# A change to a kernel

A Trainium2 kernel in Tile. Each change is traced through the code before it is run; then its result is given, and at the end why.

## The inputs

From the reference program:

~~~python
D_MODEL = 1024
BATCH = 1
SEQ = 256
DEPTH = 1
PLE_DIM = 256
HEAD_DIM = 64
D_MIX = D_MODEL
SB_HEADS = D_MIX // 2 // HEAD_DIM
RET_HEADS = D_MIX // 2 // HEAD_DIM
SB_WIDTH = SB_HEADS * HEAD_DIM
RET_WIDTH = RET_HEADS * HEAD_DIM
D_IN = 3 * SB_WIDTH + 4 * RET_WIDTH
Q_BLOCK = 128
RET_CHUNK = 128
ROPE_BASE = 10000.0
N_EXPERTS = 32
TOP_K = 4
D_EXPERT = D_MODEL
SWIGLU_LIMIT = 7.0
SWIGLU_ALPHA = 1.702
MOE_BLOCK = 128
EPS = 1e-6
GRID_W = 64
N_Q_HEADS = 8
N_KV_HEADS = 2
Q_PER_KV = N_Q_HEADS // N_KV_HEADS
ATTN_WIDTH = N_Q_HEADS * HEAD_DIM
KV_WIDTH = N_KV_HEADS * HEAD_DIM
ROPE_THETA = 10000.0
AXIAL_DIM = HEAD_DIM // 2
SSD_D_INNER = D_MODEL
SSD_HEADDIM = 64
SSD_HEADS = SSD_D_INNER // SSD_HEADDIM
SSD_GROUPS = 2
SSD_HEADS_PER_GROUP = SSD_HEADS // SSD_GROUPS
SSD_STATE = 128
CONV_K = 5
CHUNK = 128
CONV_CH = SSD_D_INNER + 2 * SSD_GROUPS * SSD_STATE
N_BRANCH = 2
D_FF = ((8 * D_MODEL // 3 + 255) // 256) * 256
D_IN_PROJ = sum(IN_SPLITS)
def setup_inputs(seed=0):
    out = dict(first_inputs(seed))
    for name, value in second_inputs(seed + 1).items():
        if name != "x":
            out[name + "_2"] = value
    return out
def setup_inputs(seed=0):
    import zlib
    import numpy as np
    out = dict(_drawn_inputs(seed))
    spreads = {}
    factors = {'sb_q_gain': 2.984,
     'b_up_gate': 4.549,
     'b_down': 5.169,
     'g_ple_norm': 8.0,
     'q_norm_2': 8.0,
     'k_norm_2': 8.0,
     'conv_b_2': 2.752}
    for name, (base, spread) in spreads.items():
        noise = np.random.default_rng([zlib.crc32(name.encode()), seed]).standard_normal(out[name].shape)
        drawn = base * np.exp(spread * noise) if base else spread * noise
        out[name] = __import__('jax').numpy.asarray(drawn.astype(out[name].dtype))
    for name, factor in factors.items():
        out[name] = (out[name] * factor).astype(out[name].dtype)
    return out
~~~

## The kernel

This version passes the check below. Parts that the changes do not touch are left out, as marked.

~~~python
import math
from contextlib import ExitStack
import numpy as np
import concourse.bass as bass
import concourse.tile as tile
from concourse import mybir
from concourse.masks import make_identity
F32 = mybir.dt.float32
F32R = mybir.dt.float32r
I32 = mybir.dt.int32
AF = mybir.ActivationFunctionType
ALU = mybir.AluOpType
AX = mybir.AxisListType
PSUM = bass.MemoryType.PSUM
P = 128
D = 1024
T = 256
EPS = 1e-6
NEG = -1e30
SLOTS = 64
CAP = 64
G = 4
STEPS1 = dict(qa=5.5, ka=11.36, decays=11, qb=17.5, columns=20, kb=20.15, stick=(12, 0.1), ret0=(22.27, 0.64), ret1=(23.29, 0.5),
              gturn=(27, 0.95), gate=(27, 0.1))
STEPS2 = dict(rows=1.15, constants=1, rope=2, chain1=4.08, chain2=7.06, chain3=11.52, conv2=(6.1, 0.55), conv0=(10, 1.01), conv1=(14.0, 0.7),
              bt=12, cb=10.91, xs0=(15.01, 0), states0=17.5, xs1=(18.61, 0.57), k=(18, 0), kturn=21, q=(22.11, 0), qturn=(22.78, 0.65),
              decay=(16.69, 1.2), values=(20.5, 1), states1=29.3, attn=(23.87, 1.42), sigmoid0=(38, 0), gate=(35.49, 1.73),
# ... lines 28 to 36 stand in the diff
def half(n):
    return slice(n * 512, n * 512 + 512)
def blk(b):
    return slice(b * P, b * P + P)
def run(gen):
    for _ in gen:
        pass
def weave(steps, pieces, per=1):
    pieces = list(pieces)
    i = 0
    for gen in steps:
        for _ in gen:
            for _ in range(per):
                if pieces and pieces[0][0] <= i:
                    pieces.pop(0)[1]()
            i += 1
    for _, f in pieces:
# ... lines 54 to 64 left out
class Net:
    def __init__(self, tc, a, out, ctx):
        self.tc, self.nc, self.a, self.out, self.ctx = tc, tc.nc, a, out, ctx
        e = ctx.enter_context
# ... lines 69 to 91 stand in the diff
        for w in parts:
            rows, n = w.shape
            self.nc.sync.dma_start(raw[:, :rows // P, o:o + n], w.rearrange("(c p) f -> p c f", p=P))
            o += n
        return raw
    def split(self, raw, c, n=512, kc=2):
        hi = self.wsp.tile([P, 2, 512], F32R, name="whi")
        lo = self.wsp.tile([P, 2, 512], F32R, name="wlo")
        self.hilo(hi[:, :kc, :n], lo[:, :kc, :n], raw[:, c:c + kc, :n])
        return hi, lo
    def hilo(self, hi, lo, src):
        a = self.nc.scalar.copy(hi, src)
        b = self.nc.vector.tensor_tensor(lo, src, f32(hi), op=ALU.subtract)
        self.last = (a.ins, b.ins)
    def ahead_of(self, es, parts, feat, rms):
        raws = [self.chunk([w[half(i)] for w in parts]) for i in range(2)]
        units = [self.split(raws[0], 0)]
        def between(n):
            if n < 2:
                units.append(self.split(raws[n], 2 - 2 * n))
            else:
                self.r = rms()
        feat(between)
        for ins in self.pin:
            es.enter_context(self.tc.issue_after(ins))
        return self.r, (raws, units)
    def lin(self, xh, xl, w, pool, ps, k0=0, nk=None, tag="lin", done=None, pre=(), last=None):
# ... lines 119 to 125 left out
        for c0 in range(0, kn, 4):
            kc = min(4, kn - c0)
            raw = pre[0][c0 // 4] if pre and c0 // 4 < len(pre[0]) else self.chunk([w[c0 * P:(c0 + kc) * P]])
# ... lines 129 to 150 left out
    def lin_t(self, xh, xl, parts, pool, tag="lin", done=None, pre=()):
        nc = self.nc
        nk = parts[0].shape[0] // P
        ps = [pool.tile([P, 2, T], F32, name=f"pt_{tag}", tag=tag) for _ in range(2)]
        for c0 in range(0, nk, 4):
            raw = pre[0][c0 // 4] if pre and c0 // 4 < len(pre[0]) else self.chunk([w[c0 * P:c0 * P + 512] for w in parts])
            for c1 in (0, 2):
                hi, lo = pre[1].pop(0) if pre and pre[1] else self.split(raw, c1)
# ... lines 159 to 169 left out
    def feat(self, x, gcol, hi, lo, pool, tag="m", between=None):
        for n in range(2):
            self.feat_half(x, gcol, hi, lo, pool, n, tag, between)
    def feat_half(self, x, gcol, hi, lo, pool, n, tag="m", between=None):
        nc = self.nc
        pools = pool if type(pool) is tuple else ((pool, tag),) * 2
        ps = [p.tile([P, 4, P], F32, name=f"tr_{t}", tag=t) for p, t in pools]
# ... lines 177 to 194 left out
        self.last, self.pin = (i.ins, j.ins), pin
    def pow(self, v, n, name, dst=None):
        r = self.sm.tile([P, n], F32, name=name, tag=f"rr{n}") if dst is None else dst
        self.powed = self.nc.gpsimd.tensor_tensor(r, v, self.mhalf[:, :n], op=ALU.pow).ins
# ... lines 199 to 203 left out
    def rms(self, x, dst=None, ss=None):
        nc = self.nc
        if ss is None:
            ss = self.squares(x, 0, self.sm.tile([P, 2, 2], F32, name="ss4"))
        self.squares(x, 1, ss)
        s2 = self.sm.tile([P, 2], F32, name="ss2")
        nc.vector.tensor_tensor(s2, ss[:, :, 0], ss[:, :, 1], op=ALU.add)
        return self.rstd(s2, 2, D, dst=dst)
# ... lines 212 to 236 left out
        self.xt = cp.tile([P, 2, D], F32, name="xt")
# ... lines 238 to 249 left out
        self.ident = cp.tile([P, P], F32, name="ident")
# ... lines 251 to 261 left out
        ps = pool.tile([P, 8], F32, name="pvec8", tag=tag)
# ... lines 263 to 288 left out
    def dma_start(self, out, in_):
        self.later.append(lambda: self.nc.sync.dma_start(out, in_))
    def more_columns(self, pool, tag):
        ps = pool.tile([P, P], F32, name="pvec", tag=tag)
# ... lines 293 to 302 left out
        nc.gpsimd.iota(pi, pattern=[[0, 1]], base=0, channel_multiplier=1)
# ... lines 304 to 326 left out
        c1 = 6.28125
# ... lines 328 to 341 left out
    def mixer(self, g8):
        nc, a, tc, xt = self.nc, self.a, self.tc, self.xt
        with ExitStack() as es:
# ... lines 345 to 350 left out
            xh = self.big.tile([P, 8, T], F32R, name="xh", tag="g0")
            xl = self.big.tile([P, 8, T], F32R, name="xl", tag="g1")
# ... lines 353 to 361 left out
            r1 = self.rms(xt, p1.tile([P, 2], F32, name="r1"))
# ... lines 363 to 415 left out
                def done(ps):
                    for b in range(2):
                        q = p2.tile([P, 8, 64], F32, name="hq", bufs=4)
                        nc.scalar.activation(q.rearrange("p h d -> p (h d)"), ps[b], AF.Copy, scale=r1[:, b:b + 1])
                        sq = p2.tile([P, 8, 64], F32, name="hsq")
                        nc.scalar.activation(sq.rearrange("p h d -> p (h d)"), ps[b], AF.Square, scale=r1[:, b:b + 1])
                        ss = self.sm.tile([P, 8], F32, name="hss")
                        nc.vector.tensor_reduce(ss, sq, AX.X, ALU.add)
                        r = self.rstd(ss, 8, 64, "h")
                        nc.vector.tensor_tensor(q, q, r.unsqueeze(2).to_broadcast([P, 8, 64]), op=ALU.mult)
                        if rope_n:
                            rc, rs = rope[rope_n]
                            sw = p2.tile([P, 8, 64], F32, name="hsq")
                            for hf in range(2):
                                s = slice(hf * 32, hf * 32 + 32)
                                o = slice((1 - hf) * 32, (1 - hf) * 32 + 32)
                                nc.vector.tensor_tensor(sw[:, :, s], q[:, :, o], rs[:, b, s].unsqueeze(1).to_broadcast([P, 8, 32]), op=ALU.mult)
                            nc.vector.tensor_tensor(q, q, rc[:, b, :].unsqueeze(1).to_broadcast([P, 8, 64]), op=ALU.mult)
                            nc.vector.tensor_tensor(q, q, sw, op=ALU.add)
                        q_.append(q)
# ... lines 436 to 447 left out
                def done(ps):
                    for b in range(2):
                        nc.scalar.activation(v[:, b, :], ps[b], AF.Copy, scale=r1[:, b:b + 1])
                        if centre:
                            h = v[:, b, :].rearrange("p (h d) -> p h d", d=64)
                            m = self.sm.tile([P, 8], F32, name="hss")
                            nc.vector.tensor_reduce(m, h, AX.X, ALU.add)
                            nc.vector.scalar_tensor_tensor(h, m.unsqueeze(2).to_broadcast([P, 8, 64]), -1.0 / 64, h, ALU.mult, ALU.add)
# ... lines 456 to 503 left out
                wt = p2.tile([P, 384], F32, name="wt", bufs=4)
# ... lines 505 to 509 left out
                    S["py"] = py_.tile([P, T], F32, name="py", tag="y")
# ... lines 511 to 518 left out
            R = {}
            def ret1(h):
                dec = K["dec"]
                z = scores(kb, qb, h)
                wt = p2.tile([P, 384], F32, name="wt", bufs=4)
# ... lines 524 to 526 left out
            def ret2(h):
                if h % 2 == 0:
                    R["py", h // 2] = pm.tile([P, T], F32, name="py", tag="m")
                values(vb, R.pop(h), h, R["py", h // 2])
            def ret3(c):
                py = R["py", c]
# ... lines 533 to 541 left out
                nc.vector.tensor_tensor(y, R["py", c], R["y2", c], op=ALU.mult)
                nc.vector.tensor_scalar(y, y, self.gc[:, GNG + c:GNG + c + 1], self.gc[:, GNB + c:GNB + c + 1], ALU.mult, ALU.add)
                R["y", c] = y
            def gate_turn(i):
                pg = pl.tile([P, 2, T], F32, name="pg", tag="lin")
# ... lines 547 to 566 left out
            po = [[], []]
            def wout(hf, done=None):
                for n in range(2):
                    yield from self.lin(mh, ml, a["w_out"][0][half(hf), half(n)], pl, po[n], k0=4 * hf, nk=8,
                                        done=(lambda ps, n=n: done(n, ps)) if done else None)
# ... lines 572 to 586 left out
            weave([group(0, qa_done, pre=pre), group(1, ka_done, pre=(self.raws, [])), group(2, va_done), group(3, qb_done), group(4, kb_done),
                   group(5, vb_done), group(6, rg_done), wout(0)], pieces, per=20)
            with ExitStack() as e1:
                for i, _ in enumerate(wout(1, add)):
                    if i == 1:
                        e1.enter_context(tc.issue_after(self.mm))
    def moe(self, stop=None):
        nc, a, tc, xt = self.nc, self.a, self.tc, self.xt
# ... lines 595 to 627 stand in the diff
                return i.ins
            def select_gates(g):
                es_ = slice(g * G, g * G + G)
                for b in range(2):
# ... lines 632 to 749 stand in the diff
                for k2 in range(4):
                    if k2 > 0:
                        normed(k2)
                    i = gather(0, k2)
                    if k2 == 1:
                        last = i
# ... lines 756 to 834 stand in the diff
        with tc.If(more > 0):
            gm = b1.tile([P, 2, 32], F32, name="gm", tag="S0")
            nc.vector.scalar_tensor_tensor(gm, posm, float(CAP + 1), gates, ALU.is_ge, ALU.mult)
            gd = tc.dram_tile([P, 2, 32], F32, name="gd")
            nc.sync.dma_start(gd, gm)
            xT, ha = (self.big.tile([P, 8, T], F32, name=f"f{i}", tag=f"g{2 + i}") for i in range(2))
# ... lines 841 to 847 stand in the diff
                        nc.tensor.transpose(ps[:, c], t[:, blk(c)], self.ident)
                    nc.vector.tensor_copy(xT[:, c0:c0 + 4, blk(b)], ps)
            with tc.For_i(0, 32, 1) as ev:
                gc = b1.tile([P, 2], F32, name="gcx", tag="S1")
                nc.sync.dma_start(gc, gd[:, :, bass.ds(ev, 1)].rearrange("p b o -> p (b o)"), allow_slow_non_contiguous=True)
                bc = b1.tile([P, 16], F32, name="bc", tag="SG0")
                nc.sync.dma_start(bc, a["b_up_gate"][0][bass.ds(ev, 1)].rearrange("o (c p) -> p (o c)", p=P), allow_slow_non_contiguous=True)
                wu = a["w_up_gate"][0][bass.ds(ev, 1)].rearrange("o (c p) f -> p (o c) f", p=P)
                wd = a["w_down"][0][bass.ds(ev, 1)].rearrange("o (c p) f -> p (o c) f", p=P)
# ... lines 857 to 868 stand in the diff
                    nc.vector.tensor_tensor(ha[:, f], ha[:, f], v[0], op=ALU.mult)
                    nc.vector.tensor_scalar(v[1], v[1], -7.0, 1.0, ALU.max, ALU.add)
                    nc.vector.tensor_tensor(ha[:, f], ha[:, f], v[1], op=ALU.mult)
                for n in range(2):
# ... lines 873 to 879 stand in the diff
                    for b in range(2):
# ... lines 881 to 896 stand in the diff
            self.rT = self.big.tile([P, 8, T], F32, name="rT", tag="g3")
            self.ss = self.sm.tile([P, 2, 2], F32, name="ss4")
        for b in range(2):
            ps = pool.tile([P, 4, P], F32, name="ptr", tag=tag)
            for c in range(4):
# ... lines 902 to 921 stand in the diff
            rT, ss = self.rT, self.ss
            if rT is None:
                self.turn_half(0, p_y, "y")
                rT, ss = self.rT, self.ss
            pr = p_h.tile([P, 2, 32], F32, name="pr", tag="ph")
            for n in range(2):
                if n == 1:
                    self.turn_half(1, p_m, "m")
                for b in range(2):
                    for k in range(4 * n, 4 * n + 4):
                        nc.tensor.matmul(pr[:, b], rT[:, k, blk(b)], self.wr[:, k], start=k == 0 and b == 0, stop=k == 7, skip_group_check=True)
# ... lines 933 to 939 stand in the diff
            wide = lambda t: t.to_broadcast([P, 2, 32])
            for b in range(2):
# ... lines 942 to 944 left out
            nc.vector.tensor_tensor(gt, lg, wide(m8[:, :, 3:4]), op=ALU.is_gt)
            flat = lambda t: t.rearrange("p b e -> p (b e)")
            nc.vector.tensor_tensor_scan(flat(cs), flat(keep), flat(eq), 0.0, ALU.mult, ALU.add)
            nc.vector.tensor_reduce(cg, gt, AX.X, ALU.add)
            nc.vector.tensor_tensor(cs, cs, wide(cg.unsqueeze(2)), op=ALU.add)
            nc.vector.scalar_tensor_tensor(eq, cs, 4.0, eq, ALU.is_le, ALU.mult)
            chosen = nc.vector.tensor_tensor(sel, eq, gt, op=ALU.add).ins
            pp = p_m.tile([P, 2, 32], F32, name="pp", tag="m")
            nc.tensor.matmul(flat(pp), ustr, flat(sel), start=True, stop=True)
# ... lines 954 to 964 stand in the diff
            for b in range(2):
                nc.scalar.activation(ex[:, b], lg[:, b], AF.Exp, bias=nm[:, b:b + 1])
            nc.vector.tensor_tensor(ex, ex, sel, op=ALU.mult)
            nc.vector.tensor_reduce(sm, ex, AX.X, ALU.add)
            nc.vector.reciprocal(sm, sm)
            nc.vector.tensor_tensor(gates, ex, wide(sm.unsqueeze(2)), op=ALU.mult)
            pgt = p_m.tile([32, T], F32, name="pgt", tag="m")
            for b in range(2):
                nc.tensor.transpose(pgt[:, blk(b)], gates[:, b], self.ident)
            nc.scalar.copy(gT, pgt)
            m = pl.tile([P, 1], F32, name="om")
            nc.vector.tensor_reduce(m, posm, AX.XY, ALU.max)
            ps = p_m.tile([1, P], F32, name="pom", tag="m")
            nc.tensor.transpose(ps, m, self.ident)
            mr = pl.tile([1, 1], F32, name="omr")
# ... lines 980 to 1004 stand in the diff
        nc = self.nc
        dg = p2.tile([P, 2, P], F32, name="diag", tag="t1", bufs=4)
        for b in range(2):
            nc.vector.tensor_scalar(dg[:, b], self.ident, r[:, b:b + 1], None, ALU.mult)
        ps = pm.tile([P, T], F32, name="prow", tag=tag)
        for b in range(2):
            nc.tensor.matmul(ps[:, blk(b)], self.ones, dg[:, b], start=True, stop=True)
        R = pool.tile([P, T], F32, name=name)
        nc.scalar.copy(R, ps)
        return R
    def gain_dma(self, ap, pool, tag="growall"):
        g = pool.tile([P, D], F32, name="growall", tag=tag)
        self.nc.sync.dma_start(g, bass.AP(tensor=ap.tensor, offset=ap.offset, ap=[[0, P], [1, D]]))
        return g
    def post_norm(self, grow, tiles):
        nc, xt = self.nc, self.xt
        ss = self.sm.tile([P, 2, 2], F32, name="ss4")
        U, r = {}, {}
# ... lines 1023 to 1039 left out
    def mixer2(self):
        nc, a, tc, xt = self.nc, self.a, self.tc, self.xt
        with ExitStack() as es:
# ... lines 1043 to 1046 left out
            pm = self.pool(es, "psmD", 4, space=PSUM)
            w = a["w_in_2"][0]
            ident, ones = self.ident, self.ones
            K = {}
            xh = p1.tile([P, 8, T], F32R, name="xh", tag="xh")
            xl = p1.tile([P, 8, T], F32R, name="xl", tag="xl")
            ss = self.squares(xt, 0, self.sm.tile([P, 2, 2], F32, name="ss4"))
            r, pre = self.ahead_of(es, [w[:, 2816:3328]], lambda f: self.feat(xt, G1PRE, xh, xl, pm, between=f),
                                   lambda: self.rms(xt, p1.tile([P, 2], F32, name="rm2"), ss))
# ... lines 1056 to 1073 left out
                at = p1.tile([64, 4, P], F32R, name="at")
# ... lines 1075 to 1113 left out
                def done(ps):
                    assert i != 0 or K["convs"] == 4
                    for j in range(2):
                        timesR(us[i % 2][:, 2 * j:2 * j + 2, 2:T + 2], ps[j])
# ... lines 1118 to 1220 left out
            Q = {}
            def qk_done(name, n):
                def done(ps):
                    for b in range(2):
                        kw = dict(tag="t2", bufs=5) if name == "q" else {}
                        q = p2.tile([P, n, 64], F32, name=f"q2_{n}", **kw)
                        sq = p2.tile([P, n, 64], F32, name=f"s2_{n}", **kw)
                        nc.scalar.activation(q.rearrange("p h d -> p (h d)"), ps[b][:, 0:n * 64], AF.Copy, scale=r[:, b:b + 1])
                        nc.scalar.activation(sq.rearrange("p h d -> p (h d)"), ps[b][:, 0:n * 64], AF.Square, scale=r[:, b:b + 1])
                        if name == "k":
                            nc.scalar.activation(vt[:, b], ps[b][:, 128:256], AF.Copy, scale=r[:, b:b + 1])
                        Q[name, b] = q, sq
# ... lines 1233 to 1262 left out
                        nc.tensor.transpose(pt[:, c, blk(b)], Q["k2", b][:, c].rearrange("p i d -> p (i d)"), ident)
                nc.scalar.copy(kT, pt)
            y = p1.tile([P, 8, T], F32, name="y")
            E, EB, ST = {}, {}, {}
# ... lines 1267 to 1273 left out
                st = ST[gg] = p1.tile([P, 2, 512], F32, name="st")
# ... lines 1275 to 1304 left out
                py = py_.tile([P, 2, T], F32, name="py", tag="y")
# ... lines 1306 to 1342 left out
                pT = p2.tile([P, 2, T], F32, name="pT", tag="E", bufs=4)
# ... lines 1344 to 1348 left out
                    Q["po"] = pm.tile([P, T], F32, name="pov", tag="m")
# ... lines 1350 to 1362 left out
            gates = p1.tile([P, 16, T], F32, name="gates")
            def copy_done(dst, k0):
                def done(ps):
                    for j in range(2):
                        timesR(dst[:, k0 + 2 * j:k0 + 2 * j + 2], ps[j])
# ... lines 1368 to 1378 left out
                sg = p2.tile([P, T], F32, name="sg", tag="t1", bufs=4)
# ... lines 1380 to 1456 left out
        nc, a, xt = self.nc, self.a, self.xt
# ... lines 1458 to 1463 left out
            xh = p1.tile([P, 8, T], F32R, name="xh")
            xl = p1.tile([P, 8, T], F32R, name="xl")
# ... lines 1466 to 1474 left out
            def done(i, ps):
                t = [p2.tile([P, 2, T], F32, name=f"ft{j}", tag=f"ft{j}") for j in range(2)]
                for j in range(2):
                    nc.vector.tensor_tensor(t[j], ps[j], K["R"], op=ALU.mult)
                nc.scalar.activation(t[0], t[0], AF.Silu)
                nc.vector.tensor_tensor(t[0], t[0], t[1], op=ALU.mult)
                self.hilo(hh[:, 2 * i:2 * i + 2], hl[:, 2 * i:2 * i + 2], t[0])
# ... lines 1482 to 1491 left out
def program(tc, a, out, stop=None, start=None):
    with ExitStack() as ctx:
# ... lines 1494 to 1496 left out
        with tc.tile_pool(name="ring2", bufs=4) as ring2, tc.tile_pool(name="big", bufs=1) as big:
# ... lines 1498 to 1501 left out
            else:
                with tc.tile_pool(name="trig", bufs=1) as tp, tc.tile_pool(name="trigp", bufs=1, space=PSUM) as pp:
# ... lines 1504 to 1548 left out
~~~

## The check

Each version is built for the chip and then run in the instruction-level simulator with its race detector on. The run must end, and the outputs must be finite and agree with the reference within bounds. A version can fail by a data race, a semaphore race, a deadlock, NaN or inf, wrong values, a read of memory that it has not written, or a refusal by the build. The simulator fills memory that was never written with NaN and refuses most reads of bytes that still belong to an earlier tile. Tile gives a tile its slot at its first write; tiles of one tag take their slots in the order in which the code first writes them, while other ready work may be reordered; a deadlock over slots is found when the kernel is built.

## Change 1, to the kernel above

~~~diff
--- before.py
+++ after.py
@@ -28,9 +28,7 @@
               sigmoid1=(46.06, 0))
 BT = (0, 1), (0, 3), (1, 1)
 PINC = 2
-AHEAD = [None, None, "g2", "g0", "g1", None, None, "g3"]
-GDVE = (1, 3, 5, 7)
-NATIVE = ((0, 1, 1), (1, 0, 1), (1, 1, 1))
+RING3 = 6
 CW, CB, GMIX, GFFN, GPLE, G1PRE, G2PRE, GSSD, GNG, GNB = 0, 60, 72, 80, 88, 96, 104, 112, 120, 124
 def f32(ap):
     return ap.bitcast(F32)
@@ -69,23 +67,27 @@
         self.cp = e(tc.tile_pool(name="const", bufs=1))
         self.rings = [e(tc.tile_pool(name="ring", bufs=4))]
         self.turn = 0
-        self.ahead = []
+        self.order = []
         self.rT = self.ss = None
         self.later = []
-        self.wsp = e(tc.tile_pool(name="wsplit", bufs=3))
+        self.right = ctx.enter_context(ExitStack())
+        self.splits()
         self.sm = e(tc.tile_pool(name="small", bufs=2))
     def pool(self, es, name, bufs=1, **kw):
         return es.enter_context(self.tc.tile_pool(name=name, bufs=bufs, reuse_waits="tile", **kw))
+    def splits(self):
+        self.wsp = self.pool(self.right, "wsplit", 3, side="right")
     def raw(self):
         self.turn += 1
         for f in self.later[:6]:
             f()
         self.later = self.later[6:]
-        tag = self.ahead.pop(0) if self.ahead else None
-        if tag:
-            pool = self.extra if tag == "ring3" else self.big
-            return pool.tile([P, 4, 512], F32, name="raw", tag=tag)
-        return self.rings[self.turn % len(self.rings)].tile([P, 4, 512], F32, name="raw")
+        pool = self.order.pop(0) if self.order else self.rings[self.turn % len(self.rings)]
+        return pool.tile([P, 4, 512], F32, name="raw")
+    def rows_of(self, w, n):
+        raw = self.raw().rearrange("p a f -> p (a f)").rearrange("p (c f) -> p c f", c=n)
+        self.nc.sync.dma_start(raw, w.rearrange("(c p) f -> p c f", p=P))
+        return raw
     def chunk(self, parts):
         raw = self.raw()
         o = 0
@@ -595,33 +597,34 @@
         NG = 32 // G
         with ExitStack() as es:
             b1 = self.pool(es, "moe1")
-            hnh = b1.tile([P, 2, D], F32R, name="hnh")
-            hnl = b1.tile([P, 2, D], F32R, name="hnl")
+            hnh = self.big.tile([P, 2, D], F32R, name="hnh", tag="g0")
+            hnl = self.big.tile([P, 2, D], F32R, name="hnl", tag="g1")
             gates = b1.tile([P, 2, 32], F32, name="gates")
             posm = b1.tile([P, 2, 32], F32, name="posm")
             iota = b1.tile([P, SLOTS], F32, name="iota")
-            bsel = b1.tile([P, P], F32R, name="bsel")
-            bh = b1.tile([P, 512], F32R, name="bh")
-            bl = b1.tile([P, 512], F32R, name="bl")
+            bT = b1.tile([P, 4, P], F32, name="bT")
             flag = b1.tile([1, 1], I32, name="flag")
             gT = b1.tile([32, T], F32, name="gT")
             b2 = self.pool(es, "moe2", 2)
-            self.extra = b1
-            self.ahead = AHEAD + [None if i % 9 else "ring3" for i in range(9 * 42)]
             p_up = self.pool(es, "psup", 2, space=PSUM)
-            p_h = self.pool(es, "psh", 1, space=PSUM)
+            p_h = self.pool(es, "psh", 2, space=PSUM)
             p_y = self.pool(es, "psy", 2, space=PSUM)
             p_m = self.pool(es, "psm", 2, space=PSUM)
-            pre = self.pre_split(a["w_up_gate"][0, 0][:, half(0)], 2)
-            route = self.route(b1, b2, p_h, p_y, p_m, gates, gT, posm, iota, bsel, bh, bl, flag)
+            self.right.close()
+            ring3 = self.pool(self.right, "ring3", RING3, side="right")
+            r0, r1 = self.rings
+            if self.turn % 2 == 0:
+                r0, r1 = r1, r0
+            self.order = ([r0, r1] * 4 + [ring3] * RING3) * 40
+            route = self.route(b1, b2, p_h, p_y, p_m, gates, gT, posm, iota, bT, flag)
             xg = self.times_gain(b1, b2)
             r, chosen = next(route)
-            S, SG, XST, CG, Y, PY, H, U = {}, {}, {}, {}, {}, {}, {}, {}
+            S, SG, XST, CG, Y, H, U = {}, {}, {}, {}, {}, {}, {}
             def select(g):
                 es_ = slice(g * G, g * G + G)
                 S[g] = [b1.tile([P, G, SLOTS], F32R, name=f"S{b}") for b in range(2)]
                 SG[g] = [b1.tile([P, G, SLOTS], F32, name=f"SG{b}") for b in range(2)]
-                XST[g] = [(b1 if g % 2 == 0 else self.big).tile([P, 4, G, 2, SLOTS], F32R, name="xst", tag=f"g{2 + i}") for i in range(2)]
+                XST[g] = self.big.tile([P, 8, G, SLOTS], F32, name="xst", tag=f"g{2 + g % 2}")
                 for b in range(2):
                     i = nc.vector.tensor_tensor(S[g][b], iota.unsqueeze(1).to_broadcast([P, G, SLOTS]),
                                             posm[:, b, es_].unsqueeze(2).to_broadcast([P, G, SLOTS]), op=ALU.is_equal)
@@ -632,118 +635,88 @@
                     nc.gpsimd.tensor_tensor(SG[g][b], f32(S[g][b]),
                                             gates[:, b, es_].unsqueeze(2).to_broadcast([P, G, SLOTS]), op=ALU.mult)
             def gather(g, k2):
+                ps = p_m.tile([P, 2, G, SLOTS], F32, name="pg", tag="m")
                 for kk in range(2):
-                    k = 2 * k2 + kk
-                    pool, tag = (p_y, "y") if g == 0 and kk else (p_m, "m")
-                    ps = pool.tile([P, 2, G, SLOTS], F32, name="pg", tag=tag)
                     for b in range(2):
                         for i, src in enumerate((hnh, hnl)):
-                            nc.tensor.matmul(ps[:, i].rearrange("p e s -> p (e s)"), src[:, b, blk(k)], S[g][b].rearrange("p e s -> p (e s)"),
-                                             start=b == 0 and i == 0, stop=b == 1, skip_group_check=True)
-                    x = XST[g][k2 // 2][:, 2 * (k2 % 2) + kk].rearrange("p e r s -> p r e s")
-                    i = nc.vector.tensor_copy(x, ps) if k in GDVE else nc.scalar.copy(x, ps)
+                            nc.tensor.matmul(ps[:, kk].rearrange("p e s -> p (e s)"), src[:, b, blk(2 * k2 + kk)], S[g][b].rearrange("p e s -> p (e s)"),
+                                             start=kk == 0 and b == 0 and i == 0, stop=b == 1 and i == 1, skip_group_check=True)
+                x = XST[g][:, 2 * k2:2 * k2 + 2]
+                i = nc.vector.tensor_copy(x, ps) if k2 % 2 else nc.scalar.copy(x, ps)
                 return i.ins
             def combine_weights(g):
-                CG[g] = []
-                for i in range(G):
+                for i in range(0, G, 2):
                     ps = p_m.tile([P, T], F32, name="pcg", tag="m")
                     for b in range(2):
-                        nc.tensor.transpose(ps[:SLOTS, blk(b)], SG[g][b][:, i], self.ident)
-                        nc.tensor.matmul(ps[SLOTS:, blk(b)], SG[g][b][:, i], self.ident, start=True, stop=True)
-                    cg = b1.tile([P, T], F32, name=f"cg{i}")
+                        nc.tensor.transpose(ps[:, blk(b)], SG[g][b][:, i:i + 2].rearrange("p e s -> p (e s)"), self.ident)
+                    cg = b1.tile([P, T], F32, name=f"cg{g % 2}{i}")
                     nc.scalar.copy(cg, ps)
-                    CG[g].append(cg)
+                    CG[(g * G + i) // 2] = cg
             def normed(k2):
                 cs = slice(k2 * 256, k2 * 256 + 256)
                 for b in range(2):
                     i = nc.scalar.activation(hnh[:, b, cs], xg[:, b, cs], AF.Copy, scale=r[:, b:b + 1])
                     nc.vector.scalar_tensor_tensor(hnl[:, b, cs], xg[:, b, cs], r[:, b:b + 1], f32(hnh[:, b, cs]), ALU.mult, ALU.subtract)
                 return i.ins
-            def up(ex, c, pre=()):
+            def up(ex):
                 xst, i = XST[ex // G], ex % G
-                w = a["w_up_gate"][0, ex][:, half(c)]
-                ps = p_up.tile([P, 512], F32, name="pu")
-                for c0 in (0, 4):
-                    raw = pre[0][c0 // 4] if pre else self.chunk([w[c0 * P:c0 * P + 512]])
-                    for c1 in (0, 2):
-                        hi, lo = pre[1].pop(0) if pre and pre[1] else self.split(raw, c1)
-                        for k in range(2):
-                            st = xst[c0 // 4][:, c1 + k, i].rearrange("p r s -> p (r s)")
-                            nc.tensor.matmul(ps, st, hi[:, k], start=c0 + c1 + k == 0, stop=False)
-                            nc.tensor.matmul(ps, st, lo[:, k], start=False, stop=False)
-                r = bsel[:, ex * 4 + c:ex * 4 + c + 1].to_broadcast([P, P])
-                nc.tensor.matmul(ps, r, bh, start=False, stop=False)
-                nc.tensor.matmul(ps, r, bl, start=False, stop=True)
-                u = b2.tile([P, 512], F32, name="u", bufs=3)
-                nc.scalar.copy(u, ps)
-                U[ex, c] = u
-            def act(ex, j):
-                ug, ul = U.pop((ex, j)), U.pop((ex, j + 2))
-                ph = p_h.tile([P, 8, P], F32, name="ph")
-                for c in range(4):
-                    nc.tensor.transpose(ph[:, c, :], ug[:, blk(c)], self.ident)
-                for c in range(4):
-                    nc.tensor.transpose(ph[:, 4 + c, :], ul[:, blk(c)], self.ident)
-                tl = b2.tile([P, 8, SLOTS], F32, name="tl", bufs=1)
-                nc.scalar.copy(tl, ph[:, :, SLOTS:2 * SLOTS])
-                h = b2.tile([P, 8, SLOTS], F32, name="h", bufs=1)
-                nc.vector.tensor_tensor(h, tl, ph[:, :, 0:SLOTS], op=ALU.add)
-                gl, li = h[:, 0:4], h[:, 4:8]
-                nc.vector.tensor_scalar(gl, gl, 7.0, None, ALU.min)
-                sg = b2.tile([P, 4, SLOTS], F32, name="sg", bufs=2)
-                nc.scalar.activation(sg, gl, AF.Sigmoid, scale=1.702)
-                nc.vector.tensor_scalar(li, li, 7.0, -7.0, ALU.min, ALU.max)
-                nc.vector.scalar_tensor_tensor(li, li, 1.0, gl, ALU.add, ALU.mult)
-                nc.vector.tensor_tensor(sg, sg, li, op=ALU.mult)
-                hst = b2.tile([P, 4, 2, SLOTS], F32R, name="hst", bufs=2)
-                self.hilo(hst[:, :, 0, :], hst[:, :, 1, :], sg)
-                H[ex, j] = sg, hst
-                return self.last[1]
-            def down(ex, j):
-                sg, hst = H.pop((ex, j))
-                if j == 0:
-                    PY[ex] = [p_y.tile([P, 512], F32, name=f"py{n}", tag="y") for n in range(2)]
-                py = PY[ex]
-                for n in range(2):
-                    raw = self.chunk([a["w_down"][0, ex][half(j), half(n)]])
-                    for hf in range(2):
-                        native = (j, n, hf) in NATIVE
-                        if not native:
-                            hi, lo = self.split(raw, 2 * hf)
-                        for kk in range(2):
-                            k = 2 * hf + kk
-                            first, last = j == 0 and k == 0, j == 1 and k == 3
-                            if native:
-                                nc.tensor.matmul(py[n][0:SLOTS], sg[:, k], raw[:, k], start=first, stop=last, skip_group_check=True)
-                                continue
-                            st = hst[:, k].rearrange("p r s -> p (r s)")
-                            nc.tensor.matmul(py[n], st, hi[:, kk], start=first, stop=False, skip_group_check=True)
-                            nc.tensor.matmul(py[n], st, lo[:, kk], start=False, stop=last, skip_group_check=True)
-                if j == 1:
-                    if ex % 2 == 0:
-                        yy = self.big.tile([P, 2, D], F32, name="yy", tag=f"g{ex % G // 2}")
-                        Y[ex], Y[ex + 1] = yy[:, 0], yy[:, 1]
+                ps = [p_up.tile([P, 512], F32, name="pu") for _ in range(2)]
+                for k in range(8):
+                    raw = self.rows_of(a["w_up_gate"][0, ex][blk(k)], 1)[:, 0]
+                    for j in range(2):
+                        for q in range(2):
+                            nc.tensor.matmul(ps[j][q * 64:q * 64 + 64], xst[:, k, i], raw[:, half(2 * q + j)], start=k == 0, stop=k == 7, skip_group_check=True)
+                u = b2.tile([P, 2, 512], F32, name="u")
+                nc.scalar.copy(u[:, 0], ps[0])
+                nc.vector.tensor_copy(u[:, 1], ps[1])
+                U[ex] = u
+            def act(ex):
+                u = U.pop(ex)
+                hT = b2.tile([P, 8, SLOTS], F32, name="hT")
+                for j in range(2):
+                    ph = p_h.tile([P, 4, 2, SLOTS], F32, name="ph")
+                    for c in range(4):
+                        nc.tensor.transpose(ph[:, c].rearrange("p q s -> p (q s)"), u[:, j, blk(c)], self.ident)
+                    h = b2.tile([P, 4, 2, SLOTS], F32, name="h")
+                    o = ex * 4 + j
+                    nc.vector.tensor_tensor(h, ph, bT[:, :, o:o + 3:2].unsqueeze(3).to_broadcast([P, 4, 2, SLOTS]), op=ALU.add)
+                    gl, li = h[:, :, 0], h[:, :, 1]
+                    nc.vector.tensor_scalar(gl, gl, 7.0, None, ALU.min)
+                    sg = b2.tile([P, 4, SLOTS], F32, name="sg")
+                    nc.scalar.activation(sg, gl, AF.Sigmoid, scale=1.702)
+                    nc.vector.tensor_scalar(li, li, 7.0, -7.0, ALU.min, ALU.max)
+                    nc.vector.scalar_tensor_tensor(li, li, 1.0, gl, ALU.add, ALU.mult)
+                    nc.vector.tensor_tensor(hT[:, 4 * j:4 * j + 4], sg, li, op=ALU.mult)
+                H[ex] = hT
+            def down(ex):
+                hT = H.pop(ex)
+                py = p_y.tile([P, 512], F32, name="py", tag="y")
+                for k in range(8):
+                    if k % 2 == 0:
+                        raw = self.rows_of(a["w_down"][0, ex][k * P:k * P + 256], 2)
                     for n in range(2):
-                        nc.scalar.copy(Y[ex][:, half(n)], py[n])
+                        nc.tensor.matmul(py[n * 64:n * 64 + 64], hT[:, k], raw[:, k % 2, half(n)], start=k == 0, stop=k == 7, skip_group_check=True)
+                if ex % 2 == 0:
+                    Y[ex // 2] = b2.tile([P, 2, 512], F32, name="yy")
+                y = Y[ex // 2][ex % 2 * 64:ex % 2 * 64 + 64]
+                nc.scalar.copy(y[:, 0], py[0:64])
+                nc.vector.tensor_copy(y[:, 1], py[64:128])
             def down_bias(n):
-                bd = b2.tile([P, 512], F32, name="bd", tag="u", bufs=3)[0:32]
+                bd = b2.tile([P, 512], F32, name="bd", tag="h")[0:32]
                 nc.scalar.dma_start(bd, a["b_down"][0][:, half(n)])
                 for b in range(2):
                     po = p_m.tile([P, 512], F32, name="pbd", tag="m")
                     nc.tensor.matmul(po, gT[:, blk(b)], bd, start=True, stop=True)
                     s = xt[:, b, half(n)]
                     nc.vector.tensor_tensor(s, s, po, op=ALU.add)
-            def combine(g, u, which=range(G), last=False):
-                b, n = u % 2, u // 2
-                pool, tag = (p_y, "y") if last and n else (p_m, "m")
-                po = pool.tile([P, 512], F32, name="po", tag=tag)
-                for i in which:
-                    mm = nc.tensor.matmul(po, CG[g][i][:, blk(b)], Y[g * G + i][:, half(n)], start=i == which[0], stop=i == which[-1])
-                s = xt[:, b, half(n)]
-                nc.vector.tensor_tensor(s, s, po, op=ALU.add)
-                return mm.ins
-            with tc.issue_after(chosen):
-                pre[1].append(self.split(pre[0][1], 0))
+            def combine(c, last=False):
+                for n in range(2):
+                    for b in range(2):
+                        pool, tag = (p_y, "y") if last and n else (p_m, "m")
+                        po = pool.tile([P, 512], F32, name="po", tag=tag)
+                        nc.tensor.matmul(po, CG[c][:, blk(b)], Y[c][:, n], start=True, stop=True)
+                        s = xt[:, b, half(n)]
+                        nc.vector.tensor_tensor(s, s, po, op=ALU.add)
             normed(0)
             last = select(0)
             with tc.issue_after(last):
@@ -756,79 +729,60 @@
             with tc.issue_after(last):
                 next(route)
                 select_gates(0)
-            extra = self.ple_proj(b1, b2, p_m, p_up)
-            for ex in range(32):
-                g, i = ex // G, ex % G
-                prev = g > 0 and i == 0
-                if ex == 0:
-                    with tc.issue_after(last):
-                        up(ex, 0, pre)
-                else:
-                    up(ex, 0)
-                if i == 3 and g + 1 < NG:
-                    with tc.issue_after(held):
-                        select(g + 1)
-                up(ex, 2)
-                if ex in (4, 5):
-                    with tc.issue_after(held):
+            extra = self.ple_proj(b1, b2, p_m)
+            with tc.manual_schedule(engines={mybir.EngineType.PE}):
+                for ex in range(32):
+                    g, i = ex // G, ex % G
+                    up(ex)
+                    if ex == 31:
+                        act(ex)
+                    if ex > 0:
+                        down(ex - 1)
+                    if ex < 31:
+                        act(ex)
+                    if ex % 2 == 0 and ex > 0:
+                        combine(ex // 2 - 1)
+                    if i == 0:
+                        combine_weights(g)
+                    if g + 1 < NG:
+                        if i == 0:
+                            select(g + 1)
+                        gather(g + 1, i)
+                        if i == 3:
+                            select_gates(g + 1)
+                    elif i < 3:
+                        next(extra)
+                    if ex in (4, 5):
                         down_bias(ex - 4)
-                if ex > 0:
-                    down(ex - 1, 1)
-                if i == 3 and g + 1 < NG:
-                    gather(g + 1, 0)
-                up(ex, 1)
-                if prev:
-                    combine(g - 1, 0)
-                act(ex, 0)
-                if i == 3 and g + 1 < NG:
-                    gather(g + 1, 1)
-                up(ex, 3)
-                if prev:
-                    combine(g - 1, 1)
-                if i == 1:
-                    combine_weights(g)
-                if i == 3 and g + 1 < NG:
-                    gather(g + 1, 2)
-                    select_gates(g + 1)
-                if g == NG - 1 and i >= 2:
-                    next(extra)
-                if g == NG - 1 and i == 3:
-                    for u in range(4):
-                        combine(g, u, range(3))
-                down(ex, 0)
-                if prev:
-                    combine(g - 1, 2)
-                    combine(g - 1, 3)
-                held = act(ex, 1)
-                if i == 3 and g + 1 < NG:
-                    gather(g + 1, 3)
-            down(31, 1)
-            self.ahead = []
-            next(extra)
-            for u in range(4):
-                combine(NG - 1, u, range(3, 4), True)
+                down(31)
+                combine(15, True)
+            self.order = []
             self.more_tokens(flag, posm, gates, hnh, hnl, b1, b2, p_up, p_m)
+            self.right.close()
+            self.splits()
             if stop != "B":
-                self.ple((b1, b2, ((p_y, "y"), (p_up, "pu")), p_m), extra)
-    def ple_proj(self, b1, b2, p_m, p_up):
+                self.ple((b1, b2, ((p_y, "y"), (p_up, "pu")), p_m))
+    def ple_proj(self, b1, b2, p_m):
         nc, a = self.nc, self.a
-        self.pj = b1.tile([P, 2, D], F32, name="pj", tag="g2")
-        p = b1.tile([P, 2, 256], F32, name="p", tag="g3")
+        self.pj = b1.tile([P, 2, D], F32, name="pj", tag="pj")
+        p = b2.tile([P, 2, 256], F32, name="p", tag="h")
         nc.sync.dma_start(p, a["p"][0, 0].rearrange("(b p) d -> p b d", p=P))
+        raw = self.rows_of(a["w_ple_proj"][0], 2)
         yield
         ps = p_m.tile([P, 2, T], F32, name="ppt", tag="m")
         for b in range(2):
             for c in range(2):
                 nc.tensor.transpose(ps[:, c, blk(b)], p[:, b, blk(c)], self.ident)
-        ph, plo = (b1.tile([P, 2, T], F32R, name=f"p{n}", tag=n) for n in ("bh", "bl"))
-        self.hilo(ph, plo, ps)
+        pT = b2.tile([P, 2, T], F32, name="pT", tag="h")
+        nc.scalar.copy(pT, ps)
         yield
-        def done(n, ps):
+        for n in range(2):
             for b in range(2):
-                nc.scalar.copy(self.pj[:, b, half(n)], ps[b])
-        for n in range(2):
-            run(self.lin(ph, plo, a["w_ple_proj"][0][:, half(n)], p_up, [], tag="pu", done=lambda ps, n=n: done(n, ps)))
-            yield
+                ps = p_m.tile([P, 512], F32, name="ppj", tag="m")
+                for c in range(2):
+                    nc.tensor.matmul(ps, pT[:, c, blk(b)], raw[:, c, half(n)], start=c == 0, stop=c == 1)
+                nc.scalar.copy(self.pj[:, b, half(n)], ps)
+        yield
     def more_tokens(self, flag, posm, gates, hnh, hnl, b1, b2, p_up, p_m):
         nc, a, tc, xt = self.nc, self.a, self.tc, self.xt
         more = nc.values_load(flag[0:1, 0:1], min_val=0, max_val=1)
@@ -841,7 +795,7 @@
             for b in range(2):
                 for c0 in (0, 4):
                     cs = slice(c0 * P, c0 * P + 512)
-                    t = b2.tile([P, 512], F32, name="xsum", tag="u", bufs=3)
+                    t = b2.tile([P, 512], F32, name="xsum", tag="u")
                     nc.vector.tensor_tensor(t, f32(hnh[:, b, cs]), f32(hnl[:, b, cs]), op=ALU.add)
                     ps = p_m.tile([P, 4, P], F32, name="pxt", tag="m")
                     for c in range(4):
@@ -857,12 +811,12 @@
                 for f in range(8):
                     v = []
                     for i in range(2):
-                        wt = self.big.tile([P, 8, P], F32, name="wtf", tag="g0")
+                        wt = b2.tile([P, 8, P], F32, name="wtf", tag="yy")
                         nc.sync.dma_start(wt, wu[:, :, blk(8 * i + f)])
                         ps = p_up.tile([P, T], F32, name="pf", tag="pu")
                         for k in range(8):
                             nc.tensor.matmul(ps, wt[:, k], xT[:, k], start=k == 0, stop=k == 7)
-                        t = b2.tile([P, T], F32, name="hf", tag="u", bufs=3)
+                        t = b2.tile([P, T], F32, name="hf", tag="u")
                         nc.vector.tensor_scalar(t, ps, bc[:, 8 * i + f:8 * i + f + 1], 7.0, ALU.add, ALU.min)
                         v.append(t)
                     nc.scalar.activation(ha[:, f], v[0], AF.Sigmoid, scale=1.702)
@@ -873,7 +827,7 @@
                     pb = [p_m.tile([P, 512], F32, name="pfd", tag="m") for _ in range(2)]
                     for k in range(8):
                         if k % 2 == 0:
-                            wt = self.big.tile([P, 2, 512], F32, name="wdf", tag="g1")
+                            wt = b2.tile([P, 2, 512], F32, name="wdf", tag="yy")
                             nc.sync.dma_start(wt, wd[:, k:k + 2, half(n)])
                         for b in range(2):
                             nc.tensor.matmul(pb[b], ha[:, k, blk(b)], wt[:, k % 2], start=k == 0, stop=k == 7)
@@ -881,16 +835,13 @@
                         nc.vector.scalar_tensor_tensor(xt[:, b, half(n)], pb[b], gc[:, b:b + 1], xt[:, b, half(n)], ALU.mult, ALU.add)
     def times_gain(self, b1, b2):
         nc, ap = self.nc, self.a["g_ffn_norm"][0]
-        xg = b1.tile([P, 2, D], F32, name="xg", tag="g3")
+        xg = b1.tile([P, 2, D], F32, name="xg", tag="pj")
         for n in range(2):
-            g = b2.tile([P, 512], F32, name="gffn", tag="u", bufs=3)
+            g = b2.tile([P, 512], F32, name="gffn", tag="u")
             nc.scalar.dma_start(g, bass.AP(tensor=ap.tensor, offset=ap.offset + n * 512, ap=[[0, P], [1, 512]]))
             for b in range(2):
                 nc.gpsimd.tensor_tensor(xg[:, b, half(n)], self.xt[:, b, half(n)], g, op=ALU.mult)
         return xg
-    def pre_split(self, w, n):
-        raw = [self.chunk([w[half(i)]]) for i in range(2)]
-        return raw, [self.split(raw[i // 2], 2 * (i % 2)) for i in range(n)]
     def turn_half(self, n, pool, tag):
         nc, xt = self.nc, self.xt
         if n == 0:
@@ -902,20 +853,20 @@
                 nc.tensor.transpose(ps[:, c, :], xt[:, b, blk(4 * n + c)], self.ident)
             nc.vector.tensor_copy(self.rT[:, 4 * n:4 * n + 4, blk(b)], ps)
             nc.scalar.activation(self.junk, xt[:, b, half(n)], AF.Square, accum_out=self.ss[:, b, n:n + 1])
-    def route(self, b1, b2, p_h, p_y, p_m, gates, gT, posm, iota, bsel, bh, bl, flag):
+    def route(self, b1, b2, p_h, p_y, p_m, gates, gT, posm, iota, bT, flag):
         nc, a, tc, xt = self.nc, self.a, self.tc, self.xt
         with ExitStack() as es:
             pl = self.pool(es, "route")
-            braw = b2.tile([P, 512], F32, name="braw", tag="u", bufs=3)
+            braw = b2.tile([P, 512], F32, name="braw", tag="hT")
             nc.scalar.dma_start(braw, a["b_up_gate"][0].rearrange("e (q f) -> (e q) f", f=512))
-            io_i = b2.tile([P, SLOTS], I32, name="io_i", tag="u", bufs=3)
+            io_i = b2.tile([P, SLOTS], I32, name="io_i", tag="sg")
             nc.gpsimd.iota(io_i, pattern=[[1, SLOTS]], base=1, channel_multiplier=0)
             nc.gpsimd.tensor_copy(iota, io_i)
             if CAP < SLOTS:
                 nc.gpsimd.memset(iota[:, CAP:], -5.0)
-            ustr = b2.tile([P, P], F32, name="ustr", tag="tl", bufs=1)
+            ustr = b2.tile([P, P], F32, name="ustr", tag="sg")
             nc.gpsimd.affine_select(ustr, self.ones, pattern=[[1, P]], compare_op=ALU.is_gt, fill=0.0, base=0, channel_multiplier=-1)
-            wide6 = b2.tile([P, 8, 2, 32], F32, name="wide6", tag="hst", bufs=2)
+            wide6 = b2.tile([P, 8, 2, 32], F32, name="wide6", tag="h")
             keep, lg, gt, eq, cs, sel = (wide6[:, i] for i in range(6))
             nc.gpsimd.memset(keep, 1.0)
             nc.gpsimd.memset(keep[:, 1, 0:1], 0.0)
@@ -933,7 +884,6 @@
             s2 = self.sm.tile([P, 2], F32, name="ss2")
             nc.vector.tensor_tensor(s2, ss[:, :, 0], ss[:, :, 1], op=ALU.add)
             r = self.rstd(s2, 2, D, dst=b1.tile([P, 2], F32, name="rff"))
-            powed = self.powed
             ex = gt
             m8 = pl.tile([P, 2, 8], F32, name="m8")
             cg = pl.tile([P, 2], F32, name="cgt")
@@ -954,11 +904,10 @@
             nc.tensor.matmul(pp[:, 1], self.ones, sel[:, 0], start=False, stop=True, skip_group_check=True)
             nc.vector.scalar_tensor_tensor(posm, pp, 1.0, sel, ALU.add, ALU.mult)
             yield r, chosen
-            nc.scalar.copy(bsel, self.ident)
-            with tc.issue_after(powed):
-                nc.gpsimd.tensor_scalar(braw, braw, 0.5, None, ALU.mult)
-                nc.gpsimd.tensor_copy(bh, braw)
-                nc.gpsimd.tensor_tensor(bl, braw, f32(bh), op=ALU.subtract)
+            pb = p_y.tile([P, 4, P], F32, name="pb", tag="y")
+            for c in range(4):
+                nc.tensor.transpose(pb[:, c], braw[:, blk(c)], self.ident)
+            nc.scalar.copy(bT, pb)
             nm = pl.tile([P, 2], F32, name="nm")
             sm = pl.tile([P, 2], F32, name="smx")
             nc.vector.tensor_scalar(nm, m8[:, :, 0], -1.0, None, ALU.mult)
@@ -980,25 +929,22 @@
             nc.vector.tensor_reduce(mr, ps, AX.X, ALU.max)
             nc.vector.tensor_scalar(flag, mr, float(CAP + 1), None, ALU.is_ge)
         yield
-    def ple(self, pools, rest):
+    def ple(self, pools):
         nc, a, xt = self.nc, self.a, self.xt
         p1, p2, pw, pm = pools
-        xh = p1.tile([P, 8, T], F32R, name="plexh", tag="hnh")
-        xl = p1.tile([P, 8, T], F32R, name="plexl", tag="hnl")
+        xh = self.big.tile([P, 8, T], F32R, name="plexh", tag="g0")
+        xl = self.big.tile([P, 8, T], F32R, name="plexl", tag="g1")
         w = a["w_ple_gate"][0]
         def done(n, ps):
             for b in range(2):
-                gt = p2.tile([P, 512], F32, name="gt", tag="u", bufs=3)
+                gt = p2.tile([P, 512], F32, name="gt", tag="u")
                 s = xt[:, b, half(n)]
                 nc.scalar.activation(gt, ps[b], AF.Sigmoid, scale=r[:, b:b + 1])
                 nc.vector.tensor_tensor(gt, gt, self.pj[:, b, half(n)], op=ALU.mult)
                 nc.vector.tensor_tensor(s, s, gt, op=ALU.add)
-        def rms():
-            r = self.rms(xt, p1.tile([P, 2], F32, name="rple", tag="rple"))
-            next(rest)
-            return r
         with ExitStack() as es:
-            r, pre = self.ahead_of(es, [w[:, half(0)]], lambda f: self.feat(xt, GPLE, xh, xl, pm, between=f), rms)
+            r, pre = self.ahead_of(es, [w[:, half(0)]], lambda f: self.feat(xt, GPLE, xh, xl, pm, between=f),
+                                   lambda: self.rms(xt, p1.tile([P, 2], F32, name="rple", tag="rple")))
             for n, (pool, tag) in enumerate(pw):
                 run(self.lin(xh, xl, w[:, half(n)], pool, [], tag=tag, done=lambda ps, n=n: done(n, ps), pre=() if n else pre))
     def broadcast_rows(self, r, pool, p2, pm, name, tag="m"):
~~~

### Trace

1. The diff, in order.
 - Constants: `AHEAD`, `GDVE` and `NATIVE` go, `RING3 = 6` comes.
 - `Net`: `wsplit` moves to a right-side pool; `self.order` picks raw pools; `rows_of` loads full-width rows.
 - `moe` pools: `hnh`, `hnl` take big tags g0, g1; `bT` replaces `bsel`, `bh`, `bl`; `psh` has 2 buffers; `ring3` takes the place of `wsplit`.
 - `select`/`gather`: one F32 `XST` per group, big g2/g3.
 - `combine_weights`, `up`, `act`, `down`, `combine`: plain fp32, two 64-partition halves per bank.
 - Main loop: PE under `manual_schedule`.
 - `ple_proj`, `more_tokens`, `times_gain`, `route`, `ple`: new tags (`pj`, `h`, `yy`, `sg`, `hT`, and in `ple` big tags g0, g1); tag `u` loses `bufs=3`.

2. PSUM space. `ph` was `[P, 8, P]` F32, 4 KiB, two banks, one buffer. It is now `[P, 4, 2, SLOTS]`, 2 KiB, two buffers. 2 + 2 + 2 + 2 = 8 banks, and `pr` under tag `ph` is smaller. It fits.

3. SBUF space, relative to the passing code. In `moe1`, `hnh` and `hnl` (16 KiB), `bh`, `bl`, `bsel` (4.5), tags g2, g3 (16) and ring3 (8) go, 44.5 KiB; `bT` (2) and `pj` (8) come. The cg, S and SG tiles keep their totals. `moe2` was u 6, tl 2, h 2, sg 2, hst 4 = 16 KiB; now u 8, hT 4, h 4, sg 2, yy 8 = 26. On the right, wsplit was 3 × 8 = 24 KiB and ring3 is 6 × 8 = 48. In bytes: -45568 + 10240 + 10240 + 24576 = -512. The `moe` peak does not grow. After `self.right.close()`, `self.splits()` needs only 24 KiB where 48 stood.

4. Do the right-side close and reopen break a stack or leave a race? `small` and the moe pools are on the default side, the right side holds one pool at a time. Both pools come through `self.pool` with `reuse_waits="tile"`. No `split` call runs between the two closes: `up`, `down` and `ple_proj` no longer call it. `ple` uses `self.wsp` only after `self.splits()`. Closed on the printed lines.

5. `self.order`: 8 ring entries and 6 ring3 entries per 14, times 40 = 560. Uses are 32 × (8 + 4) + 1 = 385. `r0, r1 = self.rings` needs two rings; the lines that append `ring2` are left out.

6. `gather`. `ps[:, kk]` is 256 columns, so both kk share one bank. The first matmul of kk=0 has start true; kk=1 starts without it. By the Trainium skill's PSUM page, the first clears the bits of the whole bank on its quadrants, so kk=1 at columns 256-511 finds clear bits and overwrites, then adds three terms. kk=0 has finished its four matmuls before that. hi and lo now add in PSUM, and `XST[:, 2*k2:2*k2+2]` receives `[P, 2, 4, 64]`. k2 = 0..3 fills all 8 columns. Right.

7. `up`. `raw` is `[P, 2048]` rows of k. For j=0: q=0 uses `half(0)`, q=1 `half(2)`; j=1 uses halves 1 and 3. Formerly `act(ex, j)` paired c=j with c=j+2, the same pairs. Outputs are partitions 0-63 and 64-127 of one bank, each with start at k=0. Does q=1's start clear q=0's bits? The zero region covers only the written quadrants, 2 and 3 against 0 and 1, so they are independent. Both operands span 128 rows, so no two row tiles meet in the bank.

8. `act`. Transposing `u[:, j, blk(c)]` gives `[f, (q s)]`, matching `ph[:, c]`. Bias: `braw` row is e*4+q, so `bT[f, c, e*4+q]`; the slice `o:o + 3:2` with o = ex*4+j takes j and j+2. Last trip: o=125 takes 125 and 127, inside 128. The old 0.5 factor existed because bias landed in both 64-row halves and those were summed; now it is added once, so dropping it is correct. The add reads one PSUM tensor and one SBUF tensor, which VectorE permits. Its bias pattern has three free dims (4, 2, broadcast 64); `s3s3d3_tt` names three 3-D patterns. `hT[:, 4*j:4*j+4]` gives k = 4j+c.

9. `down`. Raw k, k+1 come as `[P, 2, 1024]`; `raw[:, k % 2, half(n)]` meets `hT[:, k]`. n=0 goes to partitions 0-63, n=1 to 64-127, separate zero regions. Copies: for odd ex, `py[0:64]` goes to y partitions 64-127, and for even ex `py[64:128]` goes to 0-63. Is a shift of start partition legal? The operand rule in the skill gives each operand its own start address and one channel count, and the Vector hold model records input and output quadrants separately. ACT and DVE read different quadrants of the bank, so concurrency would not collide.

10. `combine`. CG rows come from transposing `(e s)` of experts i, i+1, so row (e%2)*64+s. Y rows use `ex % 2 * 64`. The contraction over 128 sums both experts. Index: `(g * G + i) // 2` for i=0,2. At ex=2 `combine(0)` follows `down(1)`; at ex=4 `combine(1)` follows `down(3)` and still uses cg02, untouched because `combine_weights(1)` writes cg1x. At ex=8, cg00 is rewritten after `combine(0)`. At the end `down(31)` precedes `combine(15)`.

11. Lifetimes in the PE order. XST[g+1] takes the tag of XST[g-1], whose last reader is `up(4g-1)`, before `gather(g+1, 0)`. rT on g3 is read by `pr` before XST[1] is written. S[g+1] is written at i=0 after `gather(g, 3)` in the previous group; SG[g+1] at i=3 after `combine_weights(g)` at i=0. `hnh`, `hnl` on g0, g1 have no other tenant until `plexh`, `plexl`; raws and `yy` left those tags. `u` has two buffers: `up(ex+1)` waits only for copies whose sources PE has finished.

12. Can tag `h` deadlock? `p` is written at ex=28 and transposed at ex=29 after `act(29)`. Meanwhile `act(29)` needs two h tiles. With one slot held, h0 is used and released by ACT and DVE alone, then h1 takes it. Even if h1 had to wait for `p`, the PE transposes into two `ph` banks precede the transpose of `p` and need no h slot. pT is held to ex=30 in the same way, and PE reaches its matmuls. `wide6` ends in `route`, before `act(0)`. `bd` is consumed by PE just after its DMA.

13. Can the projection's `raw` deadlock? It is taken at ex=28 and read at ex=30, with up(29), down(28), up(30), down(29) = 24 loads between. The selected pool has one slot held. Tile takes slots from a free pool, so at least three others circulate. A strict rotation would block `up(30)` ahead of its releasing matmul on the fixed PE order; the slot description speaks against rotation.

14. `extra`: three yields, `next` at ex 28, 29, 30 for g=7, i<3. `xg` on tag `pj` is last read by `normed(3)`, before `self.pj` is written. `route`: `braw` (tag `hT`) is DMAed, transposed into a p_y bank and copied to `bT` before the first `act`. io_i and ustr fit tag `sg`.

15. `more_tokens`: `wtf` and `wdf` are 4 KiB on `yy`, same as Y. `v` holds two `u` tiles of two buffers; the next f waits for their vector uses. `hf` writes T columns, 1 KiB. No cycle.

16. Weighing. No printed line gives a wrong index, unwritten read or overflow. The riskiest new access is the long-held projection `raw` under fixed PE order, closed by free-pool allocation; next come the partition-shifted copies into `y`, closed by per-operand starts. The left-out ring lines and `manual_schedule` details leave some risk of a build-time slot cycle. The forecast is a pass.

Verdict before the run: it passes the check (chance of passing: 77 in 100).

### Result

The version passed the check. It also gave the right result on a Trainium2 chip.

## Why change 1 passed

A near version deadlocked:

~~~text
DeadlockException: Deadlock detected!
Tile wtf_5852 (needed by I-5836, BassTileLoopBlock from kernel.py::804) is waiting for a slot of tag 'g0' of pool 'big' (bufs=1); all of that tag's slots are held by hnh_1484.
If the tiles on a line above must be live at the same time, raise bufs= for their tag or give some of them another tag.
  line 1491, in kernel: with tile.TileContext(nc, schedule_with_timeline_sim=True) as tc:
~~~

From that version to this one:

~~~diff
--- before.py
+++ after.py
@@ -812,5 +812,5 @@
                     v = []
                     for i in range(2):
-                        wt = self.big.tile([P, 8, P], F32, name="wtf", tag="g0")
+                        wt = b2.tile([P, 8, P], F32, name="wtf", tag="yy")
                         nc.sync.dma_start(wt, wu[:, :, blk(8 * i + f)])
                         ps = p_up.tile([P, T], F32, name="pf", tag="pu")
@@ -828,5 +828,5 @@
                     for k in range(8):
                         if k % 2 == 0:
-                            wt = self.big.tile([P, 2, 512], F32, name="wdf", tag="g1")
+                            wt = b2.tile([P, 2, 512], F32, name="wdf", tag="yy")
                             nc.sync.dma_start(wt, wd[:, k:k + 2, half(n)])
                         for b in range(2):
~~~

The easiest place to break was the fallback in `more_tokens`. The change moves `hnh` and `hnl` into `big` under tags `g0` and `g1`, and the code under `tc.If(more > 0)` still reads both for `xsum`, just before `tc.For_i(0, 32, 1)`.

The near version kept `wtf` on `g0`. Its message says that `wtf_5852`, needed by a `BassTileLoopBlock`, waits for the one slot of `g0` in `big`, held by `hnh_1484`. Likely `hnh`, made outside the `If`, is released only once the whole conditional block is past, while that block needs the slot inside. The message shows the wait, not that release point. `wdf` on `g1` against `hnl` has the same shape; the message does not name it.

Before the change the same `wtf` and `wdf` lines were safe: `hnh` and `hnl` lay in `b1`, and the `yy` tiles on `g0` and `g1` had their last readers, the combines, before the `If`.

This version writes `b2.tile([P, 8, P], F32, name="wtf", tag="yy")`, and `wdf` likewise. `yy` has two 4 KiB buffers, and its last outside reader, `combine(15, True)`, stands before `more_tokens`. `xT` and `ha` stay on `g2` and `g3`, whose `XST` tiles were also finished earlier. The deciding rule, a slot shared only with tiles finished before the block, comes from the message and the code.

The trace in hindsight. The forecast was right. The deciding place is step 15: it puts `wtf` and `wdf` on `yy` at 4 KiB and ends "No cycle", but does not ask why they had to leave `g0` and `g1`. Step 11 says `hnh` and `hnl` have no other tenant until `plexh`, which is true, without noting that `more_tokens` reads them inside the `If`. So the real risk was closed only in part, and step 16 ranked another access first.

The recounts hold: -512 bytes, 385 loads of 560 entries, 24 loads between. Step 5 rested on left-out ring lines and step 13 on a guess about slot rotation; the pass settles that no slot cycle arises there. The chip run settles the outputs on its data, including the partition-shifted copies.

To carry over. When a tile moves to a one-buffer tag, check whether it is still read inside a conditional block that also writes tiles of that tag in a loop. Give those inner tiles a tag whose earlier outside tiles are all finished before the block, with no reader inside it.
